# A change to a kernel

A Trainium2 kernel in Tile for eight cores. Each change is traced through the code before it is run; then its result is given, and at the end why.

## The inputs

From the reference program:

~~~python
D_MODEL = 1024
BATCH = 1
SEQ = 512
DEPTH = 2
CHUNK = 64
Q_BLOCK = 128
N_MIXERS = 2
ATTN_HEADS = 8
ATTN_HEAD_DIM = 64
ATTN_WIDTH = ATTN_HEADS * 2 * ATTN_HEAD_DIM
ROPE_DIM = ATTN_HEAD_DIM // 4
ROPE_THETA = 500000.0
CONV_WIDTH = 3
CONV_CH = D_MODEL
D_FF = -(-8 * D_MODEL // (3 * 256)) * 256
ALPHA = (2 * DEPTH) ** 0.25
BETA = (8 * DEPTH) ** -0.25
N_ATTN_LAYERS = (DEPTH + 1) // 2
N_CONV_LAYERS = DEPTH // 2
LN_EPS = 1e-5
NEG_INF = -1e30
kernel_name = "hybrid_diffattn_shortconv_deepnorm"
_drawn_inputs = setup_float32
def setup_float32(seed: int = 0) -> dict:
    key = jax.random.key(0)
    ks = jax.random.split(key, 18)
    f32 = jnp.float32
    def nrm(k, shape, scale):
        return jax.random.normal(k, shape, f32) * scale
    NA, NC, Dh = N_ATTN_LAYERS, N_CONV_LAYERS, ATTN_HEAD_DIM
    return {
        'x': nrm(ks[0], (BATCH, SEQ, D_MODEL), 1.0),
        'attn_w_qkv': nrm(ks[1], (NA, D_MODEL, 3 * ATTN_WIDTH), D_MODEL ** -0.5),
        'attn_w_o': nrm(ks[2], (NA, ATTN_WIDTH, D_MODEL), ATTN_WIDTH ** -0.5 * BETA),
        'attn_lambda_q1': nrm(ks[3], (NA, Dh), 0.1),
        'attn_lambda_k1': nrm(ks[4], (NA, Dh), 0.1),
        'attn_lambda_q2': nrm(ks[5], (NA, Dh), 0.1),
        'attn_lambda_k2': nrm(ks[6], (NA, Dh), 0.1),
        'attn_subln_g': 1.0 + nrm(ks[7], (NA, 2 * Dh), 0.02),
        'conv_w_in': nrm(ks[8], (NC, D_MODEL, 3 * CONV_CH), D_MODEL ** -0.5),
        'conv_w': nrm(ks[9], (NC, CONV_WIDTH, CONV_CH), CONV_WIDTH ** -0.5),
        'conv_w_out': nrm(ks[10], (NC, CONV_CH, D_MODEL), CONV_CH ** -0.5 * BETA),
        'ffn_w_gate': nrm(ks[11], (DEPTH, D_MODEL, D_FF), D_MODEL ** -0.5),
        'ffn_w_up': nrm(ks[12], (DEPTH, D_MODEL, D_FF), D_MODEL ** -0.5),
        'ffn_w_down': nrm(ks[13], (DEPTH, D_FF, D_MODEL), D_FF ** -0.5 * BETA),
        'ln1_g': 1.0 + nrm(ks[14], (DEPTH, D_MODEL), 0.02),
        'ln1_b': nrm(ks[15], (DEPTH, D_MODEL), 0.02),
        'ln2_g': 1.0 + nrm(ks[16], (DEPTH, D_MODEL), 0.02),
        'ln2_b': nrm(ks[17], (DEPTH, D_MODEL), 0.02),
    }
def setup_float32(seed=0):
    import zlib
    import numpy as np
    out = dict(_drawn_inputs(seed))
    spreads = {}
    factors = {'attn_lambda_q1': 6.489,
     'attn_lambda_k1': 4.713,
     'attn_lambda_q2': 8.0,
     'attn_subln_g': 8.0}
    for name, (base, spread) in spreads.items():
        noise = np.random.default_rng([zlib.crc32(name.encode()), seed]).standard_normal(out[name].shape)
        drawn = base * np.exp(spread * noise) if base else spread * noise
        out[name] = __import__('jax').numpy.asarray(drawn.astype(out[name].dtype))
    for name, factor in factors.items():
        out[name] = (out[name] * factor).astype(out[name].dtype)
    return out
def setup_inputs():
    return {k: jnp.asarray(v).astype(jnp.bfloat16) for k, v in setup_float32(0).items()}
~~~

## The kernel

This version passes the check below.

~~~python
import math
from contextlib import ExitStack
import ml_dtypes
import numpy as np
import concourse.bass as bass
from concourse import mybir
A8 = ("core_a", "core_b", "hbm")
BF = mybir.dt.bfloat16
F32 = mybir.dt.float32
I32 = mybir.dt.int32
ACT = mybir.ActivationFunctionType
ALU = mybir.AluOpType
AX = mybir.AxisListType
ALPHA = 4.0 ** 0.25
EPS = 1e-5
LAM_INIT = 0.2
GROUPS = [list(range(8))]
def input_shard_spec():
    return {
        "attn_w_o": (None, A8, None),
        "conv_w": (None, None, A8),
        "conv_w_out": (None, A8, None),
        "ffn_w_gate": (None, None, A8),
        "ffn_w_up": (None, None, A8),
        "ffn_w_down": (None, A8, None),
    }
def _consts():
    ident = np.eye(128, dtype=np.float32)
    p = np.arange(128)
    avg = ((p[:, None] % 32) == (p[None, :] % 32)).astype(np.float32) * (1.0 / 1024)
    pos = np.arange(512, dtype=np.float32)
    inv = np.float32(500000.0) ** (-np.arange(0, 16, 2, dtype=np.float32) / np.float32(16))
    ang = pos[:, None] * inv[None, :]
    c, s = np.cos(ang), np.sin(ang)
    ct = np.concatenate([c, c], -1).reshape(4, 128, 1, 16)
    st = np.concatenate([-s, s], -1).reshape(4, 128, 1, 16)
    ct = np.broadcast_to(ct, (4, 128, 4, 16)).transpose(1, 0, 2, 3).reshape(128, 256)
    st = np.broadcast_to(st, (4, 128, 4, 16)).transpose(1, 0, 2, 3).reshape(128, 256)
    u = np.zeros((128, 128), np.float32)
    v = np.zeros((128, 128), np.float32)
    for r in (0, 64):
        u[r, :64] = 1.0
        v[r, 64:] = -1e30
    f32c = np.concatenate([ident, avg, ct, st], 1).astype(np.float32)
    bfc = np.concatenate([ident, u, v], 1).astype(ml_dtypes.bfloat16)
    return np.ascontiguousarray(f32c), np.ascontiguousarray(bfc)
def kernel(tc, ins, outs):
    nc = tc.nc
    x = ins["x"]
    out = outs[0]
    f32c, bfc = _consts()
    f32d = nc.inline_tensor(f32c, name="cf32")
    bfd = nc.inline_tensor(bfc, name="cbf16")
    pid = nc.sync.partition_id()
    with ExitStack() as es:
        P1 = es.enter_context(tc.sbuf_pool(name="p1", bufs=1))
        W2 = es.enter_context(tc.sbuf_pool(name="w2", bufs=2))
        W4 = es.enter_context(tc.sbuf_pool(name="w4", bufs=4))
        PB = es.enter_context(tc.tile_pool(name="pb", bufs=4, space=bass.MemoryType.PSUM))
        PM = es.enter_context(tc.tile_pool(name="pm", bufs=2, space=bass.MemoryType.PSUM))
        PS = es.enter_context(tc.tile_pool(name="ps", bufs=2, space=bass.MemoryType.PSUM))
        nc.scalar.preload_act_table_set("natural_log_exp_and_others")
        cb = P1.tile([128, 384], BF, name="cb")
        cf = P1.tile([128, 768], F32, name="cf")
        xt = [P1.tile([128, 1024], BF, name=f"x{i}") for i in range(4)]
        wq = P1.tile([128, 8, 384], BF, name="wq")
        wqv = ins["attn_w_qkv"][0].rearrange("(k p) (j h f) -> p k j h f", p=128, j=3, h=8)
        def load_qkv(h):
            for j in range(3):
                nc.sync.dma_start(out=wq[:, 4 * h:4 * h + 4, j * 128:(j + 1) * 128], in_=wqv[:, 4 * h:4 * h + 4, j, bass.ds(pid, 1), :].rearrange("p k h f -> p k (h f)"))
        nc.sync.dma_start(out=xt[0][:], in_=x[0, 0:128, :])
        nc.scalar.dma_start(out=cb[:], in_=bfd[:, :])
        load_qkv(0)
        nc.scalar.dma_start(out=cf[:], in_=f32d[:, :])
        nc.sync.dma_start(out=xt[1][:], in_=x[0, 128:256, :])
        load_qkv(1)
        for i in (2, 3):
            nc.sync.dma_start(out=xt[i][:], in_=x[0, i * 128:(i + 1) * 128, :])
        idb, um, vm = cb[:, 0:128], cb[:, 128:256], cb[:, 256:384]
        idf, avg = cf[:, 0:128], cf[:, 128:256]
        ctab, stab = cf[:, 256:512], cf[:, 512:768]
        lamv = P1.tile([128, 4, 64], BF, name="lamv")
        for i, n in enumerate(("attn_lambda_q1", "attn_lambda_k1", "attn_lambda_q2", "attn_lambda_k2")):
            nc.gpsimd.dma_start(out=lamv[:, i, :], in_=ins[n][0:1, :].broadcast_to([128, 64]))
        gsub = P1.tile([128, 1], BF, name="gsub")
        nc.gpsimd.dma_start(out=gsub[:], in_=ins["attn_subln_g"].rearrange("o e -> e o"))
        wo = P1.tile([128, 1024], BF, name="wo")
        nc.sync.dma_start(out=wo[:], in_=ins["attn_w_o"][0])
        xown = x[0].rearrange("(t r j) (q c) -> t r q j c", t=2, r=8, j=32, q=4)
        res0 = []
        for t in range(2):
            r = P1.tile([128, 256], BF, name=f"res0_{t}")
            nc.sync.dma_start(out=r[:], in_=xown[t, bass.ds(pid, 1)].rearrange("r q j c -> (r q) j c"))
            res0.append(r)
        gt, bt = {}, {}
        def load_gb():
            for nm in ("ln1", "ln2"):
                for kind, d in (("g", gt), ("b", bt)):
                    for l in range(2):
                        tl = P1.tile([128, 256], BF, name=f"{nm}{kind}{l}")
                        src = ins[f"{nm}_{kind}"][l].rearrange("(q o c) -> q o c", q=4, o=1)
                        nc.sync.dma_start(out=tl[:], in_=src.broadcast_to([4, 32, 256]))
                        d[nm, l] = tl[:]
        wg, wu, wd = [], [], []
        def load_ffn(l):
            g = P1.tile([128, 8, 352], BF, name=f"wg{l}")
            u = P1.tile([128, 8, 352], BF, name=f"wu{l}")
            d = P1.tile([128, 3, 1024], BF, name=f"wd{l}")
            for h in range(2):
                nc.sync.dma_start(out=g[:, 4 * h:4 * h + 4], in_=ins["ffn_w_gate"][l].rearrange("(k p) f -> p k f", p=128)[:, 4 * h:4 * h + 4])
                nc.sync.dma_start(out=u[:, 4 * h:4 * h + 4], in_=ins["ffn_w_up"][l].rearrange("(k p) f -> p k f", p=128)[:, 4 * h:4 * h + 4])
            for k in range(2):
                nc.sync.dma_start(out=d[:, k], in_=ins["ffn_w_down"][l, k * 128:(k + 1) * 128, :])
            nc.sync.dma_start(out=d[0:96, 2], in_=ins["ffn_w_down"][l, 256:352, :])
            wg.append(g), wu.append(u), wd.append(d)
        load_ffn(0)
        load_gb()
        wi = P1.tile([128, 8, 384], BF, name="wi")
        wiv = ins["conv_w_in"][0].rearrange("(k p) (j h f) -> p k j h f", p=128, j=3, h=8)
        for j in range(3):
            nc.sync.dma_start(out=wi[:, :, j * 128:(j + 1) * 128], in_=wiv[:, :, j, bass.ds(pid, 1), :].rearrange("p k h f -> p k (h f)"))
        wc = P1.tile([128, 3], BF, name="wc")
        nc.sync.dma_start(out=wc[:], in_=ins["conv_w"][0].rearrange("j c -> c j"))
        wco = P1.tile([128, 1024], BF, name="wco")
        nc.sync.dma_start(out=wco[:], in_=ins["conv_w_out"][0])
        load_ffn(1)
        lp = P1.tile([128, 2, 64], F32, name="lp")
        nc.vector.tensor_mul(lp[:], lamv[:, 0::2, :], lamv[:, 1::2, :])
        ls = P1.tile([128, 2], F32, name="ls")
        nc.vector.tensor_reduce(ls[:], lp[:], axis=AX.X, op=ALU.add)
        le = P1.tile([128, 2], F32, name="le")
        nc.scalar.activation(le[:], ls[:], ACT.Exp)
        nlam = P1.tile([128, 1], F32, name="nlam")
        nc.vector.scalar_tensor_tensor(nlam[:], le[:, 1:2], -LAM_INIT, le[:, 0:1], op0=ALU.add, op1=ALU.subtract)
        gs8 = P1.tile([128, 1], F32, name="gs8")
        nc.vector.tensor_scalar_mul(gs8[:], gsub[:], 1.0 - LAM_INIT)
        wcf = P1.tile([128, 3], F32, name="wcf")
        nc.vector.tensor_copy(wcf[:], wc[:])
        epst = P1.tile([128, 1], F32, name="epst")
        nc.vector.memset(epst[:], EPS)
        ub = P1.tile([128, 514], F32, name="ub")
        nc.vector.memset(ub[:, 0:2], 0.0)
        def nat(ap):
            return ap.rearrange("p (r s a) -> p r s a", r=8, s=2)
        def perm(ap):
            return ap.rearrange("p (s r a) -> p r s a", s=2, r=8)
        xT0 = P1.tile([128, 8, 512], BF, name="xT0")
        qkT = P1.tile([128, 2, 512], BF, name="qkT")
        qkv = [P1.tile([128, 384], BF, name=f"qkv{i}") for i in range(4)]
        def qkv_tile(ti):
            pt = PM.tile([128, 8, 128], BF, name="pm")
            for k in range(8):
                nc.tensor.transpose(pt[:, k, :], xt[ti][:, k * 128:(k + 1) * 128], idb)
            sl = slice(ti * 128, (ti + 1) * 128)
            nc.vector.tensor_copy(xT0[:, 0:4, sl], pt[:, 0:4, :])
            nc.scalar.copy(xT0[:, 4:8, sl], pt[:, 4:8, :])
            pq = PB.tile([128, 384], F32, name="pb")
            for k in range(8):
                nc.tensor.matmul(pq[:], xT0[:, k, sl], wq[:, k, :], start=(k == 0), stop=(k == 7))
            o = qkv[ti]
            nc.scalar.copy(o[:], pq[:])
            pv = pq[:, 0:256].rearrange("p (g d) -> p g d", g=4)
            cs = ctab[:, ti * 64:(ti + 1) * 64].rearrange("p (g d) -> p g d", g=4)
            sn = stab[:, ti * 64:(ti + 1) * 64].rearrange("p (g d) -> p g d", g=4)
            t1 = W2.tile([128, 4, 16], F32, name="rt1")
            t2 = W2.tile([128, 4, 16], F32, name="rt2")
            nc.vector.tensor_mul(t1[:], pv[:, :, 0:16], cs)
            nc.vector.tensor_mul(t2[:, :, 0:8], pv[:, :, 8:16], sn[:, :, 0:8])
            nc.vector.tensor_mul(t2[:, :, 8:16], pv[:, :, 0:8], sn[:, :, 8:16])
            nc.vector.tensor_add(o[:, 0:256].rearrange("p (g d) -> p g d", g=4)[:, :, 0:16], t1[:], t2[:])
            pk = PS.tile([128, 2, 128], BF, name="ps")
            for j in range(2):
                nc.tensor.transpose(pk[:, j, :], o[:, j * 128:(j + 1) * 128], idb)
            nc.vector.tensor_copy(qkT[:, :, sl], pk[:])
        oT = [P1.tile([128, 256], BF, name=f"oT{t}") for t in range(2)]
        def attn_q(ti):
            n = (ti + 1) * 128
            sl = slice(ti * 128, (ti + 1) * 128)
            mx = W2.tile([128, 2], F32, name="mx")
            ss = W2.tile([128, 2], F32, name="ss")
            sc = []
            for c in range(2):
                cp = slice(c * 64, (c + 1) * 64)
                ps = PB.tile([128, 512], F32, name="pb")
                nc.tensor.matmul(ps[:, n - 128:n], qkT[cp, 0, sl], qkT[cp, 1, n - 128:n], start=True, stop=False)
                nc.tensor.matmul(ps[:, n - 128:n], um[cp, :], vm[cp, :], start=False, stop=True)
                if n > 128:
                    nc.tensor.matmul(ps[:, 0:n - 128], qkT[cp, 0, sl], qkT[cp, 1, 0:n - 128], start=True, stop=True)
                nc.vector.reduce_max(mx[:, c:c + 1], ps[:, 0:n], axis=AX.X)
                sc.append(ps)
            nm = W2.tile([128, 2], F32, name="nm")
            nc.vector.tensor_scalar_mul(nm[:], mx[:], -0.125)
            es_ = []
            for c in range(2):
                e = W2.tile([128, 512], BF, name=f"e{c}")
                nc.scalar.activation(e[:, 0:n], sc[c][:, 0:n], ACT.Exp, bias=nm[:, c:c + 1], scale=0.125, accum_out=ss[:, c:c + 1])
                es_.append(e)
            cc = W2.tile([128, 1], F32, name="ccf")
            nc.vector.reciprocal(cc[:], ss[:, 1:2])
            cf2 = W2.tile([128, 1], F32, name="ccf2")
            nc.vector.tensor_scalar(cf2[:], ss[:, 0:1], cc[:], nlam[:], ALU.mult, ALU.mult)
            a = W2.tile([128, 512], BF, name="am")
            nc.vector.scalar_tensor_tensor(a[:, 0:n], es_[1][:, 0:n], cf2[:], es_[0][:, 0:n], op0=ALU.mult, op1=ALU.add)
            pt = PM.tile([128, 4, 128], BF, name="pm")
            for b in range(ti + 1):
                nc.tensor.transpose(pt[:, b, :], a[:, b * 128:(b + 1) * 128], idb)
            aT = W2.tile([128, 4, 128], BF, name="aT")
            nc.scalar.copy(aT[:, 0:ti + 1, :], pt[:, 0:ti + 1, :])
            po = PS.tile([128, 128], F32, name="ps")
            for b in range(ti + 1):
                nc.tensor.matmul(po[:], aT[:, b, :], qkv[b][:, 256:384], start=(b == 0), stop=(b == ti))
            sq = W2.tile([128, 128], BF, name="sq")
            s2 = W2.tile([128, 1], F32, name="s2")
            nc.scalar.activation(sq[:], po[:], ACT.Square, accum_out=s2[:])
            ev = W2.tile([128, 1], F32, name="ev")
            nc.vector.tensor_scalar(ev[:], ss[:, 0:1], ss[:, 0:1], EPS, ALU.mult, ALU.mult)
            vv = W2.tile([128, 1], F32, name="vv")
            nc.vector.tensor_scalar(vv[:], s2[:], 1.0 / 128, ev[:], ALU.mult, ALU.add)
            rr = W2.tile([128, 1], F32, name="rr")
            nc.scalar.activation(vv[:], vv[:], ACT.Ln)
            nc.scalar.activation(rr[:], vv[:], ACT.Exp, scale=-0.5)
            on = W2.tile([128, 128], BF, name="on")
            nc.vector.tensor_scalar_mul(on[:], po[:], rr[:])
            pT = PS.tile([128, 128], BF, name="ps")
            nc.tensor.transpose(pT[:], on[:], idb)
            r0 = (ti % 2) * 4
            nc.scalar.mul(perm(oT[ti // 2][:])[:, r0:r0 + 4], pT[:].rearrange("p (r s a) -> p r s a", r=4, s=2), gs8[:])
        evac_flip = [0]
        def evac(dst, src):
            evac_flip[0] ^= 1
            if evac_flip[0]:
                nc.vector.tensor_copy(dst, src)
            else:
                nc.scalar.copy(dst, src)
        def project(t, lhs, w, nk, kp):
            pb = W2.tile([128, 4, 2, 256], BF, name=f"pbuf{t}")
            for s in range(2):
                for h in range(2):
                    ps = PB.tile([128, 512], F32, name="pb")
                    for k in range(nk):
                        nc.tensor.matmul(ps[:], lhs(k)[0:kp(k), s * 128:(s + 1) * 128], w(k)[0:kp(k), h * 512:(h + 1) * 512], start=(k == 0), stop=(k == nk - 1))
                    evac(pb[:, 2 * h:2 * h + 2, s, :], ps[:].rearrange("p (q c) -> p q c", q=2))
            return pb
        def ar_ln(t, pb, res, key, last=False):
            rc = W2.tile([128, 8, 256], BF, name=f"rc{t}")
            with tc.collective(replica_groups=GROUPS, shared_outs=[rc[:]], sems=1, stream=f"s{t}") as cc:
                inc = cc.remote_dma_broadcast_einops(
                    rc[:], pb[:].rearrange("p q s c -> p (q s) c"), remote_sem=cc.sems[0],
                    rearrange="R (S a) b c -> S (b a) R c", sizes={"a": 16})
                cc.wait_inc(cc.sems[0], inc, acquire=[rc[:]])
            sm = PS.tile([128, 256], F32, name="ps")
            for r in range(8):
                nc.tensor.matmul(sm[:], idb, rc[:, r, :], start=(r == 0), stop=(r == 7))
            xx = W2.tile([128, 256], F32, name=f"xx{t}")
            mv = W2.tile([128, 2], F32, name=f"mv{t}")
            nc.vector.scalar_tensor_tensor(xx[:], res[:], ALPHA, sm[:], op0=ALU.mult, op1=ALU.add, accum_out=mv[:, 0:1])
            sq = W2.tile([128, 256], BF, name=f"sqx{t}")
            nc.scalar.activation(sq[:], xx[:], ACT.Square, accum_out=mv[:, 1:2])
            mm = PS.tile([128, 2], F32, name="ps")
            nc.tensor.matmul(mm[:], avg, mv[:], start=True, stop=True)
            nb = W2.tile([128, 2], F32, name=f"nb{t}")
            nc.vector.tensor_copy(nb[:, 0:1], mm[:, 0:1])
            nc.vector.scalar_tensor_tensor(nb[:, 1:2], mm[:, 0:1], nb[:, 0:1], epst[:], op0=ALU.mult, op1=ALU.subtract, reverse1=True)
            rs = W2.tile([128, 2], F32, name=f"rs{t}")
            nc.scalar.activation(rs[:, 0:1], mm[:, 1:2], ACT.Ln, bias=nb[:, 1:2])
            nc.scalar.activation(rs[:, 1:2], rs[:, 0:1], ACT.Exp, scale=-0.5)
            tt = W2.tile([128, 256], F32, name=f"tt{t}")
            nc.vector.scalar_tensor_tensor(tt[:], xx[:], nb[:, 0:1], gt[key], op0=ALU.subtract, op1=ALU.mult)
            if last:
                h = W2.tile([128, 256], BF, name=f"hl{t}")
            else:
                h = W2.tile([128, 256], F32, name=f"h{t}")
            nc.vector.scalar_tensor_tensor(h[:], tt[:], rs[:, 1:2], bt[key], op0=ALU.mult, op1=ALU.add)
            if last:
                fin = W2.tile([128, 8, 256], BF, name=f"fin{t}")
                with tc.collective(replica_groups=GROUPS, shared_outs=[fin[:]], sems=1, stream=f"s{t}") as cc:
                    inc = cc.remote_dma_broadcast_einops(fin[:], h[:], remote_sem=cc.sems[0], repeat="R p f -> S p R f")
                    cc.wait_inc(cc.sems[0], inc, acquire=[fin[:]])
                ov = out[0].rearrange("(t r j) (q c) -> t q j r c", t=2, r=8, j=32, q=4)
                for q in range(4):
                    eng = nc.sync if q % 2 == 0 else nc.scalar
                    eng.dma_start(out=ov[t, q], in_=fin[q * 32:(q + 1) * 32, :, :])
                return None, None
            pT = PS.tile([128, 2, 128], F32, name="ps")
            for b in range(2):
                nc.tensor.transpose(pT[:, b, :], h[:, b * 128:(b + 1) * 128], idf)
            xs = W2.tile([128, 4, 2, 32], BF, name=f"xs{t}")
            nc.vector.tensor_copy(xs[:], pT[:].rearrange("p b (q f) -> p q b f", q=4))
            xg = W2.tile([128, 8, 256], BF, name=f"xg{t}")
            with tc.collective(replica_groups=GROUPS, shared_outs=[xg[:]], sems=1, stream=f"s{t}") as cc:
                inc = cc.remote_dma_broadcast_einops(xg[:], xs[:].rearrange("p q b f -> p (q b f)"), remote_sem=cc.sems[0], repeat="R p f -> S p R f")
                cc.wait_inc(cc.sems[0], inc, acquire=[xg[:]])
            xv = xg[:].rearrange("p r (k j) -> p k r j", k=8)
            return h, xv
        def ffn(t, l, xv):
            hT = W2.tile([128, 3, 256], BF, name=f"hT{t}")
            for fb in range(3):
                m = 128 if fb < 2 else 96
                fs = slice(fb * 128, fb * 128 + m)
                pg = PM.tile([128, 2, 256], F32, name="pm")
                for j, w in enumerate((wg[l], wu[l])):
                    for k in range(8):
                        nc.tensor.matmul(pg[0:m, j, :], w[:, k, fs], xv[:, k], start=(k == 0), stop=(k == 7))
                sg = W2.tile([128, 256], F32, name="sg")
                sp = W2.tile([128, 256], F32, name="sp")
                nc.scalar.activation(sg[0:m], pg[0:m, 0, :], ACT.Exp, scale=-1.0)
                nc.vector.tensor_scalar(sg[0:m], sg[0:m], 1e30, 1.0, ALU.min, ALU.add)
                nc.scalar.activation(sp[0:m], sg[0:m], ACT.Ln)
                sr = W2.tile([128, 256], F32, name="sr")
                nc.scalar.activation(sr[0:m], sp[0:m], ACT.Exp, scale=-1.0)
                s2 = W2.tile([128, 256], F32, name="sgu")
                nc.vector.tensor_mul(s2[0:m], sr[0:m], pg[0:m, 0, :])
                nc.vector.tensor_mul(perm(hT[0:m, fb, :]), nat(s2[0:m]), nat(pg[0:m, 1, :]))
            return project(t, lambda k: hT[:, k, :], lambda k: wd[l][:, k, :], 3, lambda k: 128 if k < 2 else 96)
        def conv(t, xv):
            pc = PM.tile([128, 2, 256], F32, name="pm")
            for j in (1, 2):
                for k in range(8):
                    nc.tensor.matmul(pc[:, j - 1, :], wi[:, k, j * 128:(j + 1) * 128], xv[:, k], start=(k == 0), stop=(k == 7))
            pbt = PM.tile([128, 256], F32, name="pm")
            for k in range(8):
                nc.tensor.matmul(pbt[:], wi[:, k, 0:128], xv[:, k], start=(k == 0), stop=(k == 7))
            cs = W2.tile([128, 256], F32, name="cs")
            nc.scalar.copy(cs[:], pc[:, 0, :])
            o = t * 256
            nc.vector.tensor_mul(ub[:, o + 2:o + 258], cs[:], pc[:, 1, :])
            y = W2.tile([128, 256], F32, name="yc")
            nc.vector.tensor_scalar_mul(y[:], ub[:, o + 2:o + 258], wcf[:, 2:3])
            y1 = W2.tile([128, 256], F32, name="yc1")
            nc.vector.scalar_tensor_tensor(y1[:], ub[:, o + 1:o + 257], wcf[:, 1:2], y[:], op0=ALU.mult, op1=ALU.add)
            y2 = W2.tile([128, 256], F32, name="yc2")
            nc.vector.scalar_tensor_tensor(y2[:], ub[:, o:o + 256], wcf[:, 0:1], y1[:], op0=ALU.mult, op1=ALU.add)
            yb = W2.tile([128, 256], BF, name=f"yb{t}")
            nc.vector.tensor_mul(perm(yb[:]), nat(y2[:]), nat(pbt[:]))
            return project(t, lambda k: yb[:], lambda k: wco[:], 1, lambda k: 128)
        one = lambda k: 128
        pbs = [None, None]
        for t in range(2):
            qkv_tile(2 * t)
            qkv_tile(2 * t + 1)
            attn_q(2 * t)
            attn_q(2 * t + 1)
            pbs[t] = project(t, lambda k, t=t: oT[t][:], lambda k: wo[:], 1, one)
        with tc.manual_schedule(engines={mybir.EngineType.Pool}):
            res = list(res0)
            for stage, key in (("ffn0", ("ln1", 0)), ("conv", ("ln2", 0)), ("ffn1", ("ln1", 1)), ("end", ("ln2", 1))):
                for t in range(2):
                    h, xv = ar_ln(t, pbs[t], res[t], key, last=(stage == "end"))
                    res[t] = h
                    if stage == "conv":
                        pbs[t] = conv(t, xv)
                    elif stage != "end":
                        pbs[t] = ffn(t, int(stage[-1]), xv)
~~~

## The check

Each version is built for the chip and then run in the instruction-level simulator with its race detector on. The run must end, and the outputs must be finite and agree with the reference within bounds. A version can fail by a data race, a semaphore race, a deadlock, NaN or inf, wrong values, a read of memory that it has not written, or a refusal by the build. The simulator fills memory that was never written with NaN and refuses most reads of bytes that still belong to an earlier tile. Tile gives a tile its slot at its first write; tiles of one tag take their slots in the order in which the code first writes them, while other ready work may be reordered; a deadlock over slots is found when the kernel is built. The race detector takes semaphore waits and drains, with what follows from them, as order. Queue order serves between TensorE's matmuls and transposes, except in the row-tile case below; on another engine it does not order a compute instruction's write after an earlier compute instruction's read, whatever the distance. It also counts as data races, when nothing orders them, two engines on one PSUM bank and 32-partition quadrant, reads included; two matmuls from different row tiles of one tiling mode into one bank and quadrant; and two Pool instructions in which different Q7 cores both read or both write the same 16 partitions, the cores being counted from each operand's start partition. A wait on an engine's compute instruction covers its earlier compute instructions. Most reads of SBUF or PSUM bytes last written under another tensor's name are refused, padding included.

## Change 1, to the kernel above

~~~diff
--- before.py
+++ after.py
@@ -59,7 +59,7 @@
         PB = es.enter_context(tc.tile_pool(name="pb", bufs=4, space=bass.MemoryType.PSUM))
         PM = es.enter_context(tc.tile_pool(name="pm", bufs=2, space=bass.MemoryType.PSUM))
         PS = es.enter_context(tc.tile_pool(name="ps", bufs=2, space=bass.MemoryType.PSUM))
-        nc.scalar.preload_act_table_set("natural_log_exp_and_others")
+        nc.scalar.preload_act_table_set("exp_and_others")
         cb = P1.tile([128, 384], BF, name="cb")
         cf = P1.tile([128, 768], F32, name="cf")
         xt = [P1.tile([128, 1024], BF, name=f"x{i}") for i in range(4)]
@@ -124,6 +124,7 @@
         wco = P1.tile([128, 1024], BF, name="wco")
         nc.sync.dma_start(out=wco[:], in_=ins["conv_w_out"][0])
         load_ffn(1)
+        tc_ms = es.enter_context(tc.manual_schedule(engines={mybir.EngineType.Pool, mybir.EngineType.PE, mybir.EngineType.DVE, mybir.EngineType.Activation}))
         lp = P1.tile([128, 2, 64], F32, name="lp")
         nc.vector.tensor_mul(lp[:], lamv[:, 0::2, :], lamv[:, 1::2, :])
         ls = P1.tile([128, 2], F32, name="ls")
@@ -135,10 +136,12 @@
         gs8 = P1.tile([128, 1], F32, name="gs8")
         nc.vector.tensor_scalar_mul(gs8[:], gsub[:], 1.0 - LAM_INIT)
         wcf = P1.tile([128, 3], F32, name="wcf")
-        nc.vector.tensor_copy(wcf[:], wc[:])
         epst = P1.tile([128, 1], F32, name="epst")
         nc.vector.memset(epst[:], EPS)
-        ub = P1.tile([128, 514], F32, name="ub")
+        mhalf = P1.tile([128, 1], F32, name="mhalf")
+        nc.vector.memset(mhalf[:], -0.5)
+        dg = P1.tile([128, 3, 128], BF, name="dg")
+        ub = P1.tile([128, 514], BF, name="ub")
         nc.vector.memset(ub[:, 0:2], 0.0)
         def nat(ap):
             return ap.rearrange("p (r s a) -> p r s a", r=8, s=2)
@@ -147,13 +150,15 @@
         xT0 = P1.tile([128, 8, 512], BF, name="xT0")
         qkT = P1.tile([128, 2, 512], BF, name="qkT")
         qkv = [P1.tile([128, 384], BF, name=f"qkv{i}") for i in range(4)]
-        def qkv_tile(ti):
+        def q_x(ti):
             pt = PM.tile([128, 8, 128], BF, name="pm")
             for k in range(8):
                 nc.tensor.transpose(pt[:, k, :], xt[ti][:, k * 128:(k + 1) * 128], idb)
             sl = slice(ti * 128, (ti + 1) * 128)
             nc.vector.tensor_copy(xT0[:, 0:4, sl], pt[:, 0:4, :])
             nc.scalar.copy(xT0[:, 4:8, sl], pt[:, 4:8, :])
+        def q_w(ti):
+            sl = slice(ti * 128, (ti + 1) * 128)
             pq = PB.tile([128, 384], F32, name="pb")
             for k in range(8):
                 nc.tensor.matmul(pq[:], xT0[:, k, sl], wq[:, k, :], start=(k == 0), stop=(k == 7))
@@ -168,86 +173,110 @@
             nc.vector.tensor_mul(t2[:, :, 0:8], pv[:, :, 8:16], sn[:, :, 0:8])
             nc.vector.tensor_mul(t2[:, :, 8:16], pv[:, :, 0:8], sn[:, :, 8:16])
             nc.vector.tensor_add(o[:, 0:256].rearrange("p (g d) -> p g d", g=4)[:, :, 0:16], t1[:], t2[:])
+        def q_t(ti):
+            sl = slice(ti * 128, (ti + 1) * 128)
             pk = PS.tile([128, 2, 128], BF, name="ps")
             for j in range(2):
-                nc.tensor.transpose(pk[:, j, :], o[:, j * 128:(j + 1) * 128], idb)
+                nc.tensor.transpose(pk[:, j, :], qkv[ti][:, j * 128:(j + 1) * 128], idb)
             nc.vector.tensor_copy(qkT[:, :, sl], pk[:])
         oT = [P1.tile([128, 256], BF, name=f"oT{t}") for t in range(2)]
-        def attn_q(ti):
-            n = (ti + 1) * 128
-            sl = slice(ti * 128, (ti + 1) * 128)
-            mx = W2.tile([128, 2], F32, name="mx")
-            ss = W2.tile([128, 2], F32, name="ss")
-            sc = []
-            for c in range(2):
-                cp = slice(c * 64, (c + 1) * 64)
-                ps = PB.tile([128, 512], F32, name="pb")
-                nc.tensor.matmul(ps[:, n - 128:n], qkT[cp, 0, sl], qkT[cp, 1, n - 128:n], start=True, stop=False)
-                nc.tensor.matmul(ps[:, n - 128:n], um[cp, :], vm[cp, :], start=False, stop=True)
-                if n > 128:
-                    nc.tensor.matmul(ps[:, 0:n - 128], qkT[cp, 0, sl], qkT[cp, 1, 0:n - 128], start=True, stop=True)
-                nc.vector.reduce_max(mx[:, c:c + 1], ps[:, 0:n], axis=AX.X)
-                sc.append(ps)
-            nm = W2.tile([128, 2], F32, name="nm")
-            nc.vector.tensor_scalar_mul(nm[:], mx[:], -0.125)
-            es_ = []
-            for c in range(2):
-                e = W2.tile([128, 512], BF, name=f"e{c}")
-                nc.scalar.activation(e[:, 0:n], sc[c][:, 0:n], ACT.Exp, bias=nm[:, c:c + 1], scale=0.125, accum_out=ss[:, c:c + 1])
-                es_.append(e)
-            cc = W2.tile([128, 1], F32, name="ccf")
-            nc.vector.reciprocal(cc[:], ss[:, 1:2])
-            cf2 = W2.tile([128, 1], F32, name="ccf2")
-            nc.vector.tensor_scalar(cf2[:], ss[:, 0:1], cc[:], nlam[:], ALU.mult, ALU.mult)
-            a = W2.tile([128, 512], BF, name="am")
-            nc.vector.scalar_tensor_tensor(a[:, 0:n], es_[1][:, 0:n], cf2[:], es_[0][:, 0:n], op0=ALU.mult, op1=ALU.add)
-            pt = PM.tile([128, 4, 128], BF, name="pm")
-            for b in range(ti + 1):
-                nc.tensor.transpose(pt[:, b, :], a[:, b * 128:(b + 1) * 128], idb)
-            aT = W2.tile([128, 4, 128], BF, name="aT")
-            nc.scalar.copy(aT[:, 0:ti + 1, :], pt[:, 0:ti + 1, :])
-            po = PS.tile([128, 128], F32, name="ps")
-            for b in range(ti + 1):
-                nc.tensor.matmul(po[:], aT[:, b, :], qkv[b][:, 256:384], start=(b == 0), stop=(b == ti))
-            sq = W2.tile([128, 128], BF, name="sq")
-            s2 = W2.tile([128, 1], F32, name="s2")
-            nc.scalar.activation(sq[:], po[:], ACT.Square, accum_out=s2[:])
-            ev = W2.tile([128, 1], F32, name="ev")
-            nc.vector.tensor_scalar(ev[:], ss[:, 0:1], ss[:, 0:1], EPS, ALU.mult, ALU.mult)
-            vv = W2.tile([128, 1], F32, name="vv")
-            nc.vector.tensor_scalar(vv[:], s2[:], 1.0 / 128, ev[:], ALU.mult, ALU.add)
-            rr = W2.tile([128, 1], F32, name="rr")
-            nc.scalar.activation(vv[:], vv[:], ACT.Ln)
-            nc.scalar.activation(rr[:], vv[:], ACT.Exp, scale=-0.5)
-            on = W2.tile([128, 128], BF, name="on")
-            nc.vector.tensor_scalar_mul(on[:], po[:], rr[:])
-            pT = PS.tile([128, 128], BF, name="ps")
-            nc.tensor.transpose(pT[:], on[:], idb)
-            r0 = (ti % 2) * 4
-            nc.scalar.mul(perm(oT[ti // 2][:])[:, r0:r0 + 4], pT[:].rearrange("p (r s a) -> p r s a", r=4, s=2), gs8[:])
+        class QT:
+            def __init__(self, ti):
+                self.ti, self.n = ti, (ti + 1) * 128
+                self.sl = slice(ti * 128, (ti + 1) * 128)
+            def S(self):
+                n, sl = self.n, self.sl
+                mx = W2.tile([128, 2], F32, name="mx")
+                self.sc = []
+                for c in range(2):
+                    cp = slice(c * 64, (c + 1) * 64)
+                    ps = PB.tile([128, 512], F32, name="pb")
+                    nc.tensor.matmul(ps[:, n - 128:n], qkT[cp, 0, sl], qkT[cp, 1, n - 128:n], start=True, stop=False)
+                    nc.tensor.matmul(ps[:, n - 128:n], um[cp, :], vm[cp, :], start=False, stop=True)
+                    if n > 128:
+                        nc.tensor.matmul(ps[:, 0:n - 128], qkT[cp, 0, sl], qkT[cp, 1, 0:n - 128], start=True, stop=True)
+                    nc.vector.reduce_max(mx[:, c:c + 1], ps[:, 0:n], axis=AX.X)
+                    self.sc.append(ps)
+                self.nm = W2.tile([128, 2], F32, name="nm")
+                nc.vector.tensor_scalar_mul(self.nm[:], mx[:], -0.125)
+            def E(self):
+                n = self.n
+                self.ss = ss = W2.tile([128, 2], F32, name="ss")
+                es_ = []
+                for c in range(2):
+                    e = W2.tile([128, 512], BF, name=f"e{c}")
+                    nc.scalar.activation(e[:, 0:n], self.sc[c][:, 0:n], ACT.Exp, bias=self.nm[:, c:c + 1], scale=0.125, accum_out=ss[:, c:c + 1])
+                    es_.append(e)
+                cc = W2.tile([128, 1], F32, name="ccf")
+                nc.vector.reciprocal(cc[:], ss[:, 1:2])
+                cf2 = W2.tile([128, 1], F32, name="ccf2")
+                nc.vector.tensor_scalar(cf2[:], ss[:, 0:1], cc[:], nlam[:], ALU.mult, ALU.mult)
+                self.a = a = W2.tile([128, 512], BF, name="am")
+                nc.vector.scalar_tensor_tensor(a[:, 0:n], es_[1][:, 0:n], cf2[:], es_[0][:, 0:n], op0=ALU.mult, op1=ALU.add)
+                self.ev = W2.tile([128, 1], F32, name="ev")
+                nc.vector.tensor_scalar(self.ev[:], ss[:, 0:1], ss[:, 0:1], EPS, ALU.mult, ALU.mult)
+            def T(self):
+                ti = self.ti
+                pt = PM.tile([128, 4, 128], BF, name="pm")
+                for b in range(ti + 1):
+                    nc.tensor.transpose(pt[:, b, :], self.a[:, b * 128:(b + 1) * 128], idb)
+                self.aT = W2.tile([128, 4, 128], BF, name="aT")
+                nc.scalar.copy(self.aT[:, 0:ti + 1, :], pt[:, 0:ti + 1, :])
+            def V(self):
+                ti = self.ti
+                self.po = po = PB.tile([128, 128], F32, name="pb")
+                for b in range(ti + 1):
+                    nc.tensor.matmul(po[:], self.aT[:, b, :], qkv[b][:, 256:384], start=(b == 0), stop=(b == ti))
+                sq = W2.tile([128, 128], BF, name="sq")
+                s2 = W2.tile([128, 1], F32, name="s2")
+                nc.scalar.activation(sq[:], po[:], ACT.Square, accum_out=s2[:])
+                vv = W2.tile([128, 1], F32, name="vv")
+                nc.vector.tensor_scalar(vv[:], s2[:], 1.0 / 128, self.ev[:], ALU.mult, ALU.add)
+                self.rr = W2.tile([128, 1], F32, name="rr")
+                nc.gpsimd.tensor_tensor(self.rr[:], vv[:], mhalf[:], op=ALU.pow)
+            def O(self):
+                ti = self.ti
+                on = W2.tile([128, 128], BF, name="on")
+                nc.vector.tensor_scalar_mul(on[:], self.po[:], self.rr[:])
+                pT = PS.tile([128, 128], BF, name="ps")
+                nc.tensor.transpose(pT[:], on[:], idb)
+                r0 = (ti % 2) * 4
+                nc.scalar.mul(perm(oT[ti // 2][:])[:, r0:r0 + 4], pT[:].rearrange("p (r s a) -> p r s a", r=4, s=2), gs8[:])
         evac_flip = [0]
-        def evac(dst, src):
+        def evac(dst, src, scale):
             evac_flip[0] ^= 1
             if evac_flip[0]:
-                nc.vector.tensor_copy(dst, src)
+                if scale == 1.0:
+                    nc.vector.tensor_copy(dst, src)
+                else:
+                    nc.vector.tensor_scalar_mul(dst, src, scale)
             else:
-                nc.scalar.copy(dst, src)
-        def project(t, lhs, w, nk, kp):
+                if scale == 1.0:
+                    nc.scalar.copy(dst, src)
+                else:
+                    nc.scalar.mul(dst, src, scale)
+        pbs = [None, None]
+        def project(t, lhs, w, nk, kp, scale=1.0):
             pb = W2.tile([128, 4, 2, 256], BF, name=f"pbuf{t}")
+            pbs[t] = pb
             for s in range(2):
                 for h in range(2):
                     ps = PB.tile([128, 512], F32, name="pb")
                     for k in range(nk):
                         nc.tensor.matmul(ps[:], lhs(k)[0:kp(k), s * 128:(s + 1) * 128], w(k)[0:kp(k), h * 512:(h + 1) * 512], start=(k == 0), stop=(k == nk - 1))
-                    evac(pb[:, 2 * h:2 * h + 2, s, :], ps[:].rearrange("p (q c) -> p q c", q=2))
-            return pb
-        def ar_ln(t, pb, res, key, last=False):
+                    evac(pb[:, 2 * h:2 * h + 2, s, :], ps[:].rearrange("p (q c) -> p q c", q=2), scale)
+                    yield
+        hs = list(res0)
+        xvs = [None, None]
+        def ar_ln(t, key, last=False):
+            pb, res = pbs[t], hs[t]
             rc = W2.tile([128, 8, 256], BF, name=f"rc{t}")
             with tc.collective(replica_groups=GROUPS, shared_outs=[rc[:]], sems=1, stream=f"s{t}") as cc:
                 inc = cc.remote_dma_broadcast_einops(
                     rc[:], pb[:].rearrange("p q s c -> p (q s) c"), remote_sem=cc.sems[0],
                     rearrange="R (S a) b c -> S (b a) R c", sizes={"a": 16})
                 cc.wait_inc(cc.sems[0], inc, acquire=[rc[:]])
+            yield
             sm = PS.tile([128, 256], F32, name="ps")
             for r in range(8):
                 nc.tensor.matmul(sm[:], idb, rc[:, r, :], start=(r == 0), stop=(r == 7))
@@ -256,21 +285,25 @@
             nc.vector.scalar_tensor_tensor(xx[:], res[:], ALPHA, sm[:], op0=ALU.mult, op1=ALU.add, accum_out=mv[:, 0:1])
             sq = W2.tile([128, 256], BF, name=f"sqx{t}")
             nc.scalar.activation(sq[:], xx[:], ACT.Square, accum_out=mv[:, 1:2])
+            yield
             mm = PS.tile([128, 2], F32, name="ps")
             nc.tensor.matmul(mm[:], avg, mv[:], start=True, stop=True)
             nb = W2.tile([128, 2], F32, name=f"nb{t}")
             nc.vector.tensor_copy(nb[:, 0:1], mm[:, 0:1])
             nc.vector.scalar_tensor_tensor(nb[:, 1:2], mm[:, 0:1], nb[:, 0:1], epst[:], op0=ALU.mult, op1=ALU.subtract, reverse1=True)
-            rs = W2.tile([128, 2], F32, name=f"rs{t}")
-            nc.scalar.activation(rs[:, 0:1], mm[:, 1:2], ACT.Ln, bias=nb[:, 1:2])
-            nc.scalar.activation(rs[:, 1:2], rs[:, 0:1], ACT.Exp, scale=-0.5)
+            va = W2.tile([128, 1], F32, name=f"va{t}")
+            nc.vector.tensor_scalar_add(va[:], mm[:, 1:2], nb[:, 1:2])
+            rs = W2.tile([128, 1], F32, name=f"rs{t}")
+            nc.gpsimd.tensor_tensor(rs[:], va[:], mhalf[:], op=ALU.pow)
             tt = W2.tile([128, 256], F32, name=f"tt{t}")
             nc.vector.scalar_tensor_tensor(tt[:], xx[:], nb[:, 0:1], gt[key], op0=ALU.subtract, op1=ALU.mult)
+            yield
             if last:
                 h = W2.tile([128, 256], BF, name=f"hl{t}")
             else:
                 h = W2.tile([128, 256], F32, name=f"h{t}")
-            nc.vector.scalar_tensor_tensor(h[:], tt[:], rs[:, 1:2], bt[key], op0=ALU.mult, op1=ALU.add)
+            hs[t] = h
+            nc.vector.scalar_tensor_tensor(h[:], tt[:], rs[:], bt[key], op0=ALU.mult, op1=ALU.add)
             if last:
                 fin = W2.tile([128, 8, 256], BF, name=f"fin{t}")
                 with tc.collective(replica_groups=GROUPS, shared_outs=[fin[:]], sems=1, stream=f"s{t}") as cc:
@@ -280,7 +313,7 @@
                 for q in range(4):
                     eng = nc.sync if q % 2 == 0 else nc.scalar
                     eng.dma_start(out=ov[t, q], in_=fin[q * 32:(q + 1) * 32, :, :])
-                return None, None
+                return
             pT = PS.tile([128, 2, 128], F32, name="ps")
             for b in range(2):
                 nc.tensor.transpose(pT[:, b, :], h[:, b * 128:(b + 1) * 128], idf)
@@ -290,9 +323,9 @@
             with tc.collective(replica_groups=GROUPS, shared_outs=[xg[:]], sems=1, stream=f"s{t}") as cc:
                 inc = cc.remote_dma_broadcast_einops(xg[:], xs[:].rearrange("p q b f -> p (q b f)"), remote_sem=cc.sems[0], repeat="R p f -> S p R f")
                 cc.wait_inc(cc.sems[0], inc, acquire=[xg[:]])
-            xv = xg[:].rearrange("p r (k j) -> p k r j", k=8)
-            return h, xv
-        def ffn(t, l, xv):
+            xvs[t] = xg[:].rearrange("p r (k j) -> p k r j", k=8)
+        def ffn(t, l):
+            xv = xvs[t]
             hT = W2.tile([128, 3, 256], BF, name=f"hT{t}")
             for fb in range(3):
                 m = 128 if fb < 2 else 96
@@ -301,53 +334,92 @@
                 for j, w in enumerate((wg[l], wu[l])):
                     for k in range(8):
                         nc.tensor.matmul(pg[0:m, j, :], w[:, k, fs], xv[:, k], start=(k == 0), stop=(k == 7))
-                sg = W2.tile([128, 256], F32, name="sg")
-                sp = W2.tile([128, 256], F32, name="sp")
-                nc.scalar.activation(sg[0:m], pg[0:m, 0, :], ACT.Exp, scale=-1.0)
-                nc.vector.tensor_scalar(sg[0:m], sg[0:m], 1e30, 1.0, ALU.min, ALU.add)
-                nc.scalar.activation(sp[0:m], sg[0:m], ACT.Ln)
-                sr = W2.tile([128, 256], F32, name="sr")
-                nc.scalar.activation(sr[0:m], sp[0:m], ACT.Exp, scale=-1.0)
-                s2 = W2.tile([128, 256], F32, name="sgu")
-                nc.vector.tensor_mul(s2[0:m], sr[0:m], pg[0:m, 0, :])
-                nc.vector.tensor_mul(perm(hT[0:m, fb, :]), nat(s2[0:m]), nat(pg[0:m, 1, :]))
-            return project(t, lambda k: hT[:, k, :], lambda k: wd[l][:, k, :], 3, lambda k: 128 if k < 2 else 96)
-        def conv(t, xv):
+                    if j == 0:
+                        th = W2.tile([128, 256], F32, name="sg")
+                        nc.scalar.activation(th[0:m], pg[0:m, 0, :], ACT.Tanh, scale=0.5)
+                        s2 = W2.tile([128, 256], F32, name="sgu")
+                        nc.vector.scalar_tensor_tensor(s2[0:m], th[0:m], 1.0, pg[0:m, 0, :], op0=ALU.add, op1=ALU.mult)
+                    else:
+                        nc.vector.tensor_mul(perm(hT[0:m, fb, :]), nat(s2[0:m]), nat(pg[0:m, 1, :]))
+                    yield
+            yield from project(t, lambda k: hT[:, k, :], lambda k: wd[l][:, k, :], 3, lambda k: 128 if k < 2 else 96, 0.5)
+        def conv(t):
+            xv = xvs[t]
             pc = PM.tile([128, 2, 256], F32, name="pm")
             for j in (1, 2):
                 for k in range(8):
                     nc.tensor.matmul(pc[:, j - 1, :], wi[:, k, j * 128:(j + 1) * 128], xv[:, k], start=(k == 0), stop=(k == 7))
+                if j == 1:
+                    cs = W2.tile([128, 256], F32, name="cs")
+                    nc.scalar.copy(cs[:], pc[:, 0, :])
+                yield
+            o = t * 256
+            nc.vector.tensor_mul(ub[:, o + 2:o + 258], cs[:], pc[:, 1, :])
             pbt = PM.tile([128, 256], F32, name="pm")
             for k in range(8):
                 nc.tensor.matmul(pbt[:], wi[:, k, 0:128], xv[:, k], start=(k == 0), stop=(k == 7))
-            cs = W2.tile([128, 256], F32, name="cs")
-            nc.scalar.copy(cs[:], pc[:, 0, :])
-            o = t * 256
-            nc.vector.tensor_mul(ub[:, o + 2:o + 258], cs[:], pc[:, 1, :])
-            y = W2.tile([128, 256], F32, name="yc")
-            nc.vector.tensor_scalar_mul(y[:], ub[:, o + 2:o + 258], wcf[:, 2:3])
-            y1 = W2.tile([128, 256], F32, name="yc1")
-            nc.vector.scalar_tensor_tensor(y1[:], ub[:, o + 1:o + 257], wcf[:, 1:2], y[:], op0=ALU.mult, op1=ALU.add)
-            y2 = W2.tile([128, 256], F32, name="yc2")
-            nc.vector.scalar_tensor_tensor(y2[:], ub[:, o:o + 256], wcf[:, 0:1], y1[:], op0=ALU.mult, op1=ALU.add)
+            bs = W2.tile([128, 256], F32, name="bs")
+            nc.scalar.copy(bs[:], pbt[:])
+            py = PB.tile([128, 256], F32, name="pb")
+            for j in range(3):
+                nc.tensor.matmul(py[:], dg[:, j, :], ub[:, o + j:o + j + 256], start=(j == 0), stop=(j == 2))
             yb = W2.tile([128, 256], BF, name=f"yb{t}")
-            nc.vector.tensor_mul(perm(yb[:]), nat(y2[:]), nat(pbt[:]))
-            return project(t, lambda k: yb[:], lambda k: wco[:], 1, lambda k: 128)
+            nc.vector.tensor_mul(perm(yb[:]), nat(bs[:]), nat(py[:]))
+            yield
+            yield from project(t, lambda k: yb[:], lambda k: wco[:], 1, lambda k: 128)
         one = lambda k: 128
-        pbs = [None, None]
-        for t in range(2):
-            qkv_tile(2 * t)
-            qkv_tile(2 * t + 1)
-            attn_q(2 * t)
-            attn_q(2 * t + 1)
-            pbs[t] = project(t, lambda k, t=t: oT[t][:], lambda k: wo[:], 1, one)
-        with tc.manual_schedule(engines={mybir.EngineType.Pool}):
-            res = list(res0)
-            for stage, key in (("ffn0", ("ln1", 0)), ("conv", ("ln2", 0)), ("ffn1", ("ln1", 1)), ("end", ("ln2", 1))):
-                for t in range(2):
-                    h, xv = ar_ln(t, pbs[t], res[t], key, last=(stage == "end"))
-                    res[t] = h
-                    if stage == "conv":
-                        pbs[t] = conv(t, xv)
-                    elif stage != "end":
-                        pbs[t] = ffn(t, int(stage[-1]), xv)
+        def drive(main, side, at):
+            i = 0
+            for _ in main:
+                i += 1
+                for _k in range(at.count(i)):
+                    next(side, None)
+            for _ in side:
+                pass
+        def run(g):
+            for _ in g:
+                pass
+        def attn_head():
+            q = [QT(i) for i in range(4)]
+            q_x(0), q_x(1), q_w(0), q_w(1), q_t(0), q_t(1)
+            q[0].S(), q[0].E()
+            q[1].S(), q[1].E()
+            q_x(2)
+            q[0].T(), q_x(3), q[1].T()
+            q[0].V(), q_w(2), q[1].V()
+            q[0].O(), q_w(3), q[1].O()
+            q_t(2), q_t(3)
+            run(project(0, lambda k: oT[0][:], lambda k: wo[:], 1, one))
+            return q
+        def attn_tail(q):
+            q[2].S(), q[2].E()
+            yield
+            q[3].S(), q[3].E()
+            yield
+            q[2].T(), q[3].T()
+            yield
+            q[2].V(), q[3].V()
+            yield
+            q[2].O(), q[3].O()
+            yield
+            yield from project(1, lambda k: oT[1][:], lambda k: wo[:], 1, one)
+        qt = attn_head()
+        nc.vector.tensor_copy(wcf[:], wc[:])
+        for j in range(3):
+            nc.vector.tensor_scalar_mul(dg[:, j, :], idb, wcf[:, j:j + 1])
+        sideA = ar_ln(0, ("ln1", 0))
+        next(sideA)
+        drive(attn_tail(qt), sideA, [3, 4, 5])
+        FF = [2, 5, 6]
+        CV = [2, 7, 7]
+        for stage, key in (("ffn0", ("ln2", 0)), ("conv", ("ln1", 1)), ("ffn1", ("ln2", 1))):
+            mk = (lambda t: conv(t)) if stage == "conv" else (lambda t: ffn(t, int(stage[-1])))
+            pkey = {"ffn0": ("ln1", 0), "conv": ("ln2", 0), "ffn1": ("ln1", 1)}[stage]
+            at = CV if stage == "conv" else FF
+            sideB = ar_ln(1, pkey)
+            next(sideB)
+            drive(mk(0), sideB, at)
+            sideA = ar_ln(0, key, last=(stage == "ffn1"))
+            next(sideA)
+            drive(mk(1), sideA, at)
+        run(ar_ln(1, ("ln2", 1), last=True))
~~~

### Trace

1. The hunks in order.
- Preload: the set becomes `exp_and_others`.
- `tc_ms`: `manual_schedule` over Pool, PE, DVE and Activation, entered on the ExitStack before the lambda arithmetic; the old Pool-only `with` goes.
- Constants: the `wcf` copy moves late; new `mhalf` [128,1] F32 and `dg` [128,3,128] BF; `ub` becomes BF.
- `qkv_tile` splits into `q_x` (tag pm), `q_w` (pb), `q_t` (ps).
- `attn_q` becomes class `QT`, with S, E, T, V, O; `po` moves from ps to pb; Ln/Exp becomes a Pool `pow`.
- `evac`/`project`: a scale is added, `project` becomes a generator and sets `pbs[t]`.
- `ar_ln`: four segments, with `va` and `rs` from `pow`.
- `ffn`: Tanh replaces the Exp/Ln chain, with a yield after each j.
- `conv`: three matmuls with `dg` into `py` (pb); `bs` is new.
- Driver: `drive`, `attn_head`, `attn_tail`, and the stage loop.

2. Space. PSUM stays at PB 4 + PM 2 + PS 2 = 8 banks, and the largest tile, `pt` [128,8,128] BF, is 2048 bytes, one bank. In SBUF the tags `sp`, `sr`, `yc`, `yc1`, `yc2` go (two 1 KiB slots each), while `bs` adds 2 KiB and `dg` 768 bytes. Use falls.

3. With four engines held to code order, can a slot wait point at a later instruction? PB in the head: pq0, pq1, s00, s01 fill four slots. q1.S takes pq0's and pq1's, whose readers are in `q_w`. po0 takes s00 and pq2 takes s01, both read in `q[0].E()`. po1 takes s10, pq3 takes s11, both read in `q[1].E()`. The four `project` tiles take the slots of po0, pq2, po1 and pq3, and po0's last reader is in `q[0].O()`, earlier in code. The other three are all read by then too. The tail repeats this: q2.S, q3.S, po2, po3, then four project tiles after both O calls.

4. PS: in the head `pk` and `pT` are finished in the call that makes them. In `ar_ln`, `sm` lives only in segment 2, `mm` only in segment 3 (`nb`, `va`), `pT` only in segment 4. No PS tile crosses a yield, so interleaving cannot reverse a release. PM: the ffn `pg` crosses one yield, but the side never uses PM. conv holds `pc` and `pbt` in two slots; for t=1, `pc` takes the slot of the earlier `pc`, read by `cs` and `ub`. No cycle here.

5. SBUF double buffers over the new distances. `ev`, `am`, `aT`, `rr` are each live for two query tiles (E0, E1, then T/V/O); q2's come after O0's reads. `h{t}` is written in segment 4 and read in the next `ar_ln(t)` segment 2, before the following write, so two slots serve. `nm` is made in S and read in the following E.

6. Generator order. `next(sideA)` follows `run(project(0, ...))`, so `pbs[0]` holds a tile. `drive(attn_tail(qt), sideA, [3, 4, 5])`: the tail yields 5+4=9 times; segments 2, 3, 4 run at 3, 4, 5 and `xvs[0]` is set. Stage ffn0: `ar_ln(1, ln1 0)` starts with `pbs[1]` from the tail; `ffn(0)` yields 6+4=10, with segments at 2, 5, 6; `xvs[1]` is set before `ffn(1)`. Then `ar_ln(0, ln2 0)` reads the ffn's `pbs[0]`. In conv there are 2+1+4=7 yields, so `[2, 7, 7]` runs segment 2 at 2 and segments 3 and 4 at 7. Last: `ar_ln(0, ln2 1, last=True)` beside `ffn(1)`, then `ar_ln(1, ..., last=True)`. Keys run ln1 0, ln2 0, ln1 1, ln2 1 for both t, as before. The lambda `mk` reads `stage` within its own iteration.

7. Pool queue: could a `pow` behind `cc.wait_inc` block the send another core needs? Pool's order is the same on each core: rc0 send and wait, pow in V2 and V3, pow for s0, xg0 send and wait, rc1, and so on. Each send depends only on work earlier in this order, so every core reaches it. The ACT out-DMAs after `fin0` wait for sends whose producing work precedes them on every core. That wait is bounded.

8. PSUM sharing inside ffn: j=0 matmuls write `pg[:,0]`, Tanh (ACT) and then `scalar_tensor_tensor` (DVE) read it, then PE writes `pg[:,1]` in the same bank. Could PE collide with the reads? The tile is one tensor, and Tile serializes two engines on one bank within a tensor; ACT and DVE are also chained through `th`. The j=1 `start` clears bits only after the j=0 group is finished; the Trainium skill's PSUM page says data is not cleared. The `pc` case, `cs` copy between j=1 and j=2, closes the same way. On `po`, Square precedes the DVE read through s2, vv, rr.

9. Row tiles: the c=0 and c=1 score matmuls use partitions 0-63 and 64-127 but separate `ps` tiles, so separate banks; slot reuse has readers between.

10. Values. silu(x) = 0.5·x·(1+tanh(x/2)); `s2` holds (1+th)·g, hT is doubled, `project(..., 0.5)` halves in both branches of `evac`. Variance: `nb[:,1]` = eps − mean², `va` = E[x²] + that, and `pow` −0.5 gives the inverse root of a positive number. In attention, `vv` = s2/128 + EPS·ss0², positive.

11. Conv taps: `dg[:, j]` = identity times `wcf[:, j]` per partition, so `dg.T @ ub[o+j:...]` is tap j on offset o+j, matching the old wcf 0, 1, 2 pairing. For t=1, columns 256 and 257 come from t=0's write of 2..257; the memset fills 0..1. `wcf` is written before `dg`, `dg` before conv. The bf16 `ub` only adds rounding. Offset 2 bytes is element-aligned, as the Trainium skill's SBUF page asks.

12. Operand legality. `pow` runs on Pool with SBUF F32 [128,1] operands, all from partition 0, so no PSUM operand and no mismatch of Q7 cores. Whether Pool's `tensor_tensor` takes `ALU.pow` the Trainium skill does not say. Each DVE op has one PSUM tensor input: `s2` with th, `yb` with `bs` in SBUF, `va` with an SBUF scalar. DMAs feeding `lamv`, `gsub`, `wc` wait on no compute, so program order on DVE cannot lock on them.

13. Tables: the Trainium skill puts exp and tanh in `exp_and_others`; Ln is gone from the code. Square and Copy would at worst cost a load, since loads are placed before activations that need one.

14. Weighing: no slot cycle, unwritten read or value error follows from the lines. The riskiest new access is PE's write of `pg[:,1]` beside readers of `pg[:,0]`, closed by Tile's same-bank ordering within the tile. What remains is the `pow` operand on Pool and the wider `manual_schedule`, whose internals are not printed. A pass is expected.

Verdict before the run: it passes the check (chance of passing: 79 in 100).

### Result

The version passed the check.

## Why change 1 passed

A near version deadlocked:

~~~text
concourse.bass_interp.DeadlockException: Deadlock detected!
Tile ps_556 (needed by I-557, InstMatmult from kernel.py::290) is waiting for a slot of tag 'ps' (without tag= or offset=, a tile's tag is its name) of pool 'ps' (bufs=2); all of that tag's slots are held by ps_533, ps_544.
If the tiles on a line above must be live at the same time, raise bufs= for their tag or give some of them another tag.
Core 0, ins I-559, InstTensorCopy from kernel.py::292 deadlocked waiting for instruction I-557, InstMatmult from kernel.py::290 to complete in instruction I-559
[cut]
~~~

From that version to this one:

~~~diff
--- before.py
+++ after.py
@@ -225,5 +225,5 @@
             def V(self):
                 ti = self.ti
-                self.po = po = PS.tile([128, 128], F32, name="ps")
+                self.po = po = PB.tile([128, 128], F32, name="pb")
                 for b in range(ti + 1):
                     nc.tensor.matmul(po[:], self.aT[:, b, :], qkv[b][:, 256:384], start=(b == 0), stop=(b == ti))
~~~

The easiest place to break is the PS tag (`bufs=2`) in the attention tail, with PE, DVE, Activation and Pool held to code order. `attn_tail` runs `q[2].V(), q[3].V()` and yields. That is its fourth yield, and `drive(attn_tail(qt), sideA, [3, 4, 5])` then runs the third segment of `ar_ln(0, ...)`, which takes a slot with `mm = PS.tile([128, 2], F32, name="ps")`. The last readers of both `po` tiles, the `on` multiplications, stand in `q[2].O(), q[3].O()`, after that yield.

Here `self.po = po = PB.tile([128, 128], F32, name="pb")` keeps both `po` tiles out of PS. `sm` was consumed in the segment before, so `mm` finds a free slot.

In the near version both came from PS. Its message has ps_556 waiting while ps_533 and ps_544 hold all slots. By the hunk headers of change 1, line 290 is the `mm` matmul and line 292 the `nb[:, 0:1]` copy, so ps_556 is `mm`, and the only PS tiles whose last readers are still to come there are the two `po` tiles. The `po` readers sit behind those instructions, so the cycle closes. The rule, from the message and the code: a tag's live tiles must not fill its slots when the next tile's users precede the holders' last readers in a fixed order. PB has four slots, and the side work never uses it.

On a chip. No chip run of this version is shown, and a pass in the simulator leaves that open.

The trace in hindsight. Steps 3 and 4 decided it: step 3 follows `po2` and `po3` through PB, and step 4 confines `sm`, `mm` and `pT` to their segments.

Step 7 is false where Pool's order runs "rc0 send and wait": `cc.wait_inc` by default executes nothing and holds no engine. Later accesses to the `acquire=` buffer wait, but the `pow` it worried about has no wait from this marker ahead of it there.

The yields recount as 9, 10 and 7. Step 14 named the `pg` bank as riskiest and did not single out `po` beside `mm`, though its earlier steps close that place. Step 12 left Pool's `ALU.pow`, and step 14 the `manual_schedule` internals, to unprinted rules; the pass shows that both serve this kernel in this build and simulator, and no more.

To carry over. When a change fixes engine order and interleaves generators, list for each yield the PSUM tiles still live per tag, and check that the work inserted there needs no slot of a full tag whose last readers come later in that order.
